# A change to a kernel

A Trainium2 kernel in Tile. Each change is traced through the code before it is run; then its result is given, and at the end why.

## The inputs

From the reference program:

~~~python
D_MODEL = 1024
BATCH = 1
SEQ = 1024
DEPTH = 1
DEC_BATCH = 1
DEC_SEQ = 32
PAST_LEN = 512
CHUNK = 64
HEAD_DIM = 64
N_HEADS_A = 8
BAND_CHUNKS_A = 8
REACH_A = BAND_CHUNKS_A * CHUNK
REL_CLIP_A = 128
N_HEADS_B = 8
N_KV_B = 2
GROUP_B = N_HEADS_B // N_KV_B
WINDOW_B = 128
BAND_CHUNKS_B = WINDOW_B // CHUNK
REACH_B = BAND_CHUNKS_B * CHUNK
N_BUCKETS = 32
T5_MAX_DIST = 128
WIDTH_A = N_HEADS_A * HEAD_DIM
WIDTH_B = N_HEADS_B * HEAD_DIM
KV_WIDTH_B = N_KV_B * HEAD_DIM
MIX_WIDTH = WIDTH_A + WIDTH_B
IN_WIDTH = 3 * WIDTH_A + WIDTH_B + 2 * KV_WIDTH_B
SPLITS = (WIDTH_A, 2 * WIDTH_A, 3 * WIDTH_A, 3 * WIDTH_A + WIDTH_B, 3 * WIDTH_A + WIDTH_B + KV_WIDTH_B)
D_FF = 2816
N_MOD = 9
FFN_RES = 0.5
EPS = 1e-6
SCALE = HEAD_DIM ** -0.5
NEG_INF = -1e30
kernel_name = "hybrid_streaming_encoder_step"
_drawn_inputs = setup_inputs
def setup_inputs(seed: int = 0) -> dict:
    key = jax.random.key(seed)
    ks = iter(jax.random.split(key, 32))
    def nrm(shape, s):
        return jax.random.normal(next(ks), shape, jnp.float32) * s
    la, lb = min(REACH_A, PAST_LEN), min(REACH_B, PAST_LEN)
    return {
        "x_prompt": nrm((BATCH, SEQ, D_MODEL), 1.0),
        "x_sample": nrm((DEC_BATCH, DEC_SEQ, D_MODEL), 1.0),
        "cache_a_k": nrm((DEPTH, DEC_BATCH, la, N_HEADS_A, HEAD_DIM), 1.0),
        "cache_a_v": nrm((DEPTH, DEC_BATCH, la, N_HEADS_A, HEAD_DIM), 1.0),
        "cache_b_k": nrm((DEPTH, DEC_BATCH, lb, N_KV_B, HEAD_DIM), 1.0),
        "cache_b_v": nrm((DEPTH, DEC_BATCH, lb, N_KV_B, HEAD_DIM), 1.0),
        "c_prompt": nrm((BATCH, D_MODEL), 1.0),
        "c_sample": nrm((DEC_BATCH, D_MODEL), 1.0),
        "w_mod": nrm((DEPTH, D_MODEL, N_MOD * D_MODEL), D_MODEL ** -0.5),
        "b_mod": nrm((DEPTH, N_MOD * D_MODEL), 0.02),
        "norm_gains": 1.0 + nrm((DEPTH, 6, D_MODEL), 0.05),
        "w1_gate": nrm((DEPTH, D_MODEL, D_FF), D_MODEL ** -0.5),
        "w1_up": nrm((DEPTH, D_MODEL, D_FF), D_MODEL ** -0.5),
        "w1_down": nrm((DEPTH, D_FF, D_MODEL), D_FF ** -0.5),
        "w_in": nrm((DEPTH, D_MODEL, IN_WIDTH), D_MODEL ** -0.5),
        "w_out": nrm((DEPTH, MIX_WIDTH, D_MODEL), MIX_WIDTH ** -0.5),
        "group_gains": 1.0 + nrm((DEPTH, MIX_WIDTH), 0.05),
        "rel_bias_a": nrm((DEPTH, N_HEADS_A, 2 * REL_CLIP_A + 1), 0.2),
        "t5_bias_table": nrm((N_HEADS_B, N_BUCKETS), 0.2),
        "sinks_b": nrm((DEPTH, N_HEADS_B), 1.0),
        "w2_gate": nrm((DEPTH, D_MODEL, D_FF), D_MODEL ** -0.5),
        "w2_up": nrm((DEPTH, D_MODEL, D_FF), D_MODEL ** -0.5),
        "w2_down": nrm((DEPTH, D_FF, D_MODEL), D_FF ** -0.5),
    }
def setup_inputs(seed=0):
    import zlib
    import numpy as np
    out = dict(_drawn_inputs(seed))
    spreads = {}
    factors = {'sinks_b': 8.0}
    for name, (base, spread) in spreads.items():
        noise = np.random.default_rng([zlib.crc32(name.encode()), seed]).standard_normal(out[name].shape)
        drawn = base * np.exp(spread * noise) if base else spread * noise
        out[name] = __import__('jax').numpy.asarray(drawn.astype(out[name].dtype))
    for name, factor in factors.items():
        out[name] = (out[name] * factor).astype(out[name].dtype)
    return out
~~~

## The kernel

This version passes the check below. Parts that the changes do not touch are left out, as marked.

~~~python
from contextlib import ExitStack
import concourse.bass as bass
import concourse.tile as tile
from concourse import mybir
from concourse._compat import with_exitstack
F32 = mybir.dt.float32
F32R = mybir.dt.float32r
I32 = mybir.dt.int32
AF = mybir.ActivationFunctionType
OP = mybir.AluOpType
AX = mybir.AxisListType
PSUM = bass.MemoryType.PSUM
# ... lines 13 to 53 left out
PLAIN = 6
# ... lines 55 to 74 left out
def encoder_step(ctx: ExitStack, tc, x_prompt, x_sample, cache_a_k, cache_a_v, cache_b_k, cache_b_v,
# ... lines 76 to 82 left out
    hpool = ctx.enter_context(tc.tile_pool(name="hpool", bufs=5))
# ... lines 84 to 92 left out
        for tag, bufs in sizes.items():
# ... lines 94 to 103 left out
        return hpool.tile(shape, dt, name=name, tag="h")
# ... lines 105 to 116 left out
    def load_x(tb):
        t0, w = TB[tb]
        n = w // 128
        if tb < 2:
            X = upool.tile([128, 3, D], F32, name="X", tag="u", bufs=6)
        else:
            X = upool.tile([128, 2, D], F32, name="X2", tag="v", bufs=3)
        dma.dma_start(X, x_prompt[0, t0:t0 + 128 * n].rearrange("(c p) d -> p c d", p=128))
        xs = None
        if w % 128:
            xs = t_tile("r", [128, D], "raw", F32)
            dma.dma_start(xs[:DEC], x_sample[0])
        return X, xs
    XIN = {}
    if XFIRST:
        XIN[0] = load_x(0)
    jp = consts.tile([128, 128], I32, name="jp")
    ge.iota(jp, pattern=[[1, 128]], base=0, channel_multiplier=-1)
    ident = consts.tile([128, 128], F32, name="ident")
    ve.tensor_scalar(ident, jp, 0.0, None, op0=OP.is_equal)
    ones = consts.tile([128, 1], F32, name="ones")
    ve.memset(ones, 1.0)
    stage = s_tile([128, 128], "stage")
    dma.dma_start(stage[0:72], b_mod[0].rearrange("(r c) -> r c", c=128))
    dma.dma_start(stage[72:120], norm_gains[0].rearrange("g (r c) -> (g r) c", c=128))
    dma.dma_start(stage[120:128], group_gains[0].rearrange("(r c) -> r c", c=128))
    cst_s = s_tile([16, 128], "cst_s")
    dma.dma_start(cst_s[0:8], c_prompt[0].rearrange("(r c) -> r c", c=128))
    dma.dma_start(cst_s[8:16], c_sample[0].rearrange("(r c) -> r c", c=128))
    cp = pc("cp")
    te.transpose(cp[:, :128], stage, ident)
    te.transpose(cp[:, 128:144], cst_s, ident[:16, :16])
    cst = consts.tile([128, 128], F32, name="cst")
    ve.tensor_copy(cst, cp[:, :128])
    csil = consts.tile([128, KT, 32], F32, name="csil")
    ve.memset(csil, 0.0)
    for j in range(2):
        ae.activation(csil[:, :, j], cp[:, 128 + 8 * j:136 + 8 * j], AF.Silu)
    modT = consts.tile([128, 2, 72], F32, name="modT")
    acoef = consts.tile([128, 3, 2, KT], F32, name="acoef")
    gcoef = consts.tile([128, 3, 2, KT], F32, name="gcoef")
    def gain(i):
        return cst[:, 72 + 8 * i:80 + 8 * i]
    def mod_chunk(n):
        raws, k = [], 0
        for tag, nk in MODS[n]:
            r = t_tile(tag, [128, nk, 512], "wm")
            for i in range(0, nk, 3):
                e = min(nk, i + 3)
                dma.dma_start(r[:, i:e], w_mod[0, 128 * (k + i):128 * (k + e), 512 * n:512 * (n + 1)]
                              .rearrange("(k p) n -> p k n", p=128))
            raws += [r[:, i, :] for i in range(nk)]
            k += nk
        pm = p1("pm")
        for kk in range(2):
            for g in range(4):
                k = 2 * g + kk
                te.matmul(pm[32 * g:32 * g + 32, :], csil[:, k, :], raws[k],
                          start=kk == 0, stop=kk == 1)
        mr = h_tile([128, 512], "mr")
        ae.activation(mr, pm, AF.Copy)
        pt = p1("pmt", (128, 4, 128))
        for b in range(4):
            te.transpose(pt[:, b, :], mr[:, 128 * b:128 * b + 128], ident)
        cs = slice(4 * n, 4 * n + 4)
        ve.tensor_reduce(modT[:, :, cs], pt.rearrange("p b (g j) -> p j b g", g=4)[:, 0:2],
                         axis=AX.X, op=OP.add)
        coefs(4 * n, 4 * n + 4)
    def coefs(first, last):
        for seg in range(first // 8, (last + 7) // 8):
            lo, hi = max(first, 8 * seg), min(last, 8 * seg + 8)
            cs, ks, n = slice(lo, hi), slice(lo - 8 * seg, hi - 8 * seg), hi - lo
            ve.tensor_tensor(modT[:, :, cs], modT[:, :, cs],
                             cst[:, None, cs].to_broadcast([128, 2, n]), op=OP.add)
            sub, kind = divmod(seg, 3)
            if kind == 1:
                ve.scalar_tensor_tensor(acoef[:, sub, :, ks], modT[:, :, cs], 1.0,
                                        gain(2 * sub)[:, None, ks].to_broadcast([128, 2, n]),
                                        op0=OP.add, op1=OP.mult)
            elif kind == 2:
# ... lines 197 to 203 stand in the diff
        def fetch(i):
            if i < len(pieces):
                c0, g = pieces[i]
                w = 128 * min(3, last - c0)
                r = tiles[i] = h_tile([128, 2, 384], "wma")[:, :, :w]
                dma.dma_start(r, w_mod[0, 256 * g:256 * (g + 1), 128 * c0:128 * c0 + w]
                              .rearrange("(k p) n -> p k n", p=128))
        fetch(0)
        for i, (c0, g) in enumerate(pieces):
            n = min(3, last - c0)
            if g == 0:
                acc = [s_tile([128, 384], "macc")[:, :128 * n] for _ in range(2)]
            if i not in tiles:
# ... lines 217 to 224 stand in the diff
                for j in range(2):
                    c = csil[:, k, j:j + 1]
                    if k == 0:
                        ae.activation(acc[j], r[:, kk], AF.Copy, scale=c)
                    else:
                        ve.scalar_tensor_tensor(acc[j], r[:, kk], c, acc[j], op0=OP.mult, op1=OP.add)
                yield
            if g == 3:
                yield
                yield
                for j in range(2):
                    pt = pc("pmt", (128, 4, 128))[:, :n]
                    for b in range(n):
                        te.transpose(pt[:, b, :], acc[j][:, 128 * b:128 * b + 128], ident)
                    ve.tensor_reduce(modT[:, j, c0:c0 + n], pt, axis=AX.X, op=OP.add)
                    if j:
                        coefs(c0, c0 + n)
                    yield
    def mod_and_bias():
        bias = bias_rows()
        for _ in range(3):
            next(bias)
            yield
        for n, _ in enumerate(mod_all(16, 64)):
            if n % 4 == 3:
                next(bias, None)
            yield
        for _ in bias:
            yield
    ub = {}
    def bias_rows():
        ta = s_tile([8, 257], "ta")
        dma.dma_start(ta, rel_bias_a[0])
        ua = s_tile([8, 384], "ua")
        ve.memset(ua[:, 0:128], 0.0)
        ve.tensor_scalar(ua[:, 128:384], ta[:, 0:256], ta[:, 0:1], None, op0=OP.subtract)
        tt = s_tile([8, 32], "tt")
        dma.dma_start(tt, t5_bias_table)
        yield
        ubt = s_tile([8, 384], "ubt")
        for lo, hi, b in T5_RANGES:
            ve.tensor_copy(ubt[:, lo + 255:hi + 256], tt[:, b:b + 1].to_broadcast([8, hi - lo + 1]))
        ve.memset(ubt[:, 383:384], 0.0)
        rows = {}
        for kind, u in (("A", ua), ("B", ubt)):
            rows[kind] = dram.tile([8, 384], F32, name="rows_" + kind)
            dma.dma_start(rows[kind], u)
            ub[kind] = dram.tile([8, 128, 384], F32, name="skew_" + kind)
        yield
        for kind in "BA":
            for h in range(8):
                yield
                dma.dma_start(ub[kind][h], rows[kind][h:h + 1, :].to_broadcast([128, 384]))
                yield
        sk = consts.tile([128, 8], F32, name="sk")
        dma.dma_start(sk, bass.AP(tensor=sinks_b.tensor, offset=sinks_b.offset, ap=[[0, 128], [1, 8]]))
        sks = consts.tile([64, 4], F32, name="sks")
        for h in range(2):
            dma.dma_start(sks[32 * h:32 * h + 32], bass.AP(tensor=sinks_b.tensor, offset=sinks_b.offset + h,
                                                          ap=[[0, 32], [2, 4]]))
        nsk = consts.tile([128, 8], F32, name="nsk")
        ve.tensor_scalar(nsk, sk, -1.0, None, op0=OP.mult)
        ub["sk"], ub["sks"], ub["nsk"] = sk, sks, nsk
    def bias_tiles(kind, p, b):
        bs = s_tile([64, 160], "bias_s")
        t = ub[kind][:, :, :]
        off = t.offset + 2 * p * 128 * 384 + (128 if kind == "A" else 127)
        dma.dma_start(b, bass.AP(tensor=t.tensor, offset=off, ap=[[383, 128], [128 * 384, 2], [1, 256]]))
        for h in range(2):
            dma.dma_start(bs[32 * h:32 * h + 32], bass.AP(tensor=t.tensor, offset=off + h * 128 * 384,
                                                          ap=[[383, 32], [1, 160]]))
        ve.memset(b[0:64, :, 192:256], NEG)
        if kind == "B":
            ve.memset(b[64:128, :, 0:64], NEG)
        return bs
    def split_w(src):
        r = t_tile("r", [128, 8, 128], "raw", F32)
        dma.dma_start(r, src)
        w = t_tile("w", [128, 2, 8, 128], "w", F32R)
        ae.activation(w[:, 0], r, AF.Copy)
# ... lines 305 to 472 left out
    def begin(key, gen, first=False):
# ... lines 474 to 477 left out
    def need(key):
        while key not in done:
            step(1)
    def between(f, tb, j, H, bank=None):
        yield from resid(f, tb, j, bank)
        dma.dma_start(xs_dram[j + 1][tb], f)
        yield from norm_h(f, tb, j + 1, H, 0, bank)
    deferred = []
    def flush():
        while deferred:
            deferred.pop(0)()
    def pair_of(src, at=None):
        w = at if at is not None else t_tile("w", [128, 2, 4, 128], "w", F32R)
        ae.activation(w[:, 0], src, AF.Copy)
        deferred.append(lambda: ve.tensor_tensor(w[:, 1], src, w[:, 0], op=OP.subtract))
        return w[:, 0], w[:, 1]
    class Mat:
        def __init__(self, wm, gi):
            self.r = []
            for d in range(2):
                r = t_tile("r", [128, 4, 256], "raw")
                dma.dma_start(r, wm[0, 512 * d:512 * d + 512, 256 * gi:256 * gi + 256]
                              .rearrange("(k p) n -> p k n", p=128))
                self.r.append(r)
            self.a = {f"A{f + 1}{d + 1}": self.r[d][:, :, 128 * f:128 * f + 128] for f in range(2) for d in range(2)}
            self.done, self.places = {}, []
        def of(self, name):
            a = self.a
            if name not in a:
                x, y, op = {"S1": ("A21", "A22", OP.add), "S2": ("S1", "A11", OP.subtract),
                            "S3": ("A11", "A21", OP.subtract), "S4": ("A12", "S2", OP.subtract)}[name]
                x, y = self.of(x), self.of(y)
                a[name] = h_tile([128, 4, 128], "ws")
                ve.tensor_tensor(a[name], x, y, op=op)
            return a[name]
        def begin(self, name):
            if name not in self.done:
                self.done[name] = pair_of(self.of(name), self.places.pop(0) if self.places else None)
        def split(self, name):
            self.begin(name)
            flush()
            return self.done[name]
    class Rows:
        def __init__(self, wm, gi, whole):
            self.raw, self.w, self.whole = [], {}, {}
            for ff in (2 * gi, 2 * gi + 1):
                r = t_tile("r", [128, KT, 128], "raw")
                dma.dma_start(r, wm[0, 128 * ff:128 * ff + 128, :].rearrange("p (k n) -> p k n", n=128))
                self.raw.append(r)
            if whole:
                self.whole = {q: t_tile("ux", [128, 2, 2, 4, 128], "wd", F32R) for q in range(2)}
        def begin(self, q, hf):
            if (q, hf) not in self.w:
                at = self.whole[q][:, hf] if self.whole else None
                self.w[q, hf] = pair_of(self.raw[q][:, 4 * hf:4 * hf + 4], at)
    def product(ps, w, x, first, last):
        n = len(x[0])
        for k in range(n):
            for q, (a, b) in enumerate(((0, 0), (0, 1), (1, 0))):
                te.matmul(ps, w[a][:, k, :], x[b][k], start=first and k == 0 and q == 0,
                          stop=last and k == n - 1 and q == 2, skip_group_check=True)
    def combos(H, out, tags, parts):
        def u(tag, name):
            if tag == "ux":
                return pools["ux"].tile([128, 2, 4, 384], F32R, name=name, tag="ux")
            return upool.tile([128, 2, 4, 384], F32R, name=name, tag="u", bufs=6)
        t = out.setdefault("tiles", {})
        tags = dict(tags)
        def cut(name, s, v):
            o = t[name]
            ae.activation(o[:, 0, s, :], v, AF.Copy)
            deferred.append(lambda: ve.tensor_tensor(o[:, 1, s, :], v, o[:, 0, s, :], op=OP.subtract))
        def whole(x, s):
            z = h_tile([128, 2, 384], "z")
            ve.tensor_tensor(z, x[:, 0, s, :].bitcast(F32), x[:, 1, s, :].bitcast(F32), op=OP.add)
            return z
        def give(name):
            out[name] = [[t[name][:, e, k, :] for k in range(4)] for e in range(2)]
        steps = (slice(0, 2), slice(2, 4))
        if 0 in parts:
            for name in ("T3", "T1", "T2"):
                t[name] = u(tags[name], name.lower())
            for s in steps:
                z11 = whole(H[1][2][1], s)
                z10 = whole(H[1][2][0], s)
                z00 = whole(H[0][2][0], s)
                yield
                ve.tensor_tensor(z11, z11, z10, op=OP.subtract)
                yield
                cut("T3", s, z11)
                ve.tensor_tensor(z10, z10, z00, op=OP.subtract)
                yield
                cut("T1", s, z10)
                ve.tensor_tensor(z00, z00, z11, op=OP.add)
                yield
                cut("T2", s, z00)
                yield
            for name in ("T3", "T1", "T2"):
                give(name)
        if 1 in parts:
            t["T4"] = u(tags["T4"], "t4")
            for s in steps:
                z01 = whole(H[0][2][1], s)
                for e in range(2):
                    ve.tensor_tensor(z01, z01, t["T2"][:, e, s, :].bitcast(F32), op=OP.subtract)
                yield
                cut("T4", s, z01)
                yield
            give("T4")
    def rounds(key):
        both, n = (0, 1, 2), NF // 2
        if key == "h3":
            return [(g, (tb,)) for tb in both for g in range(LEAD)] + [(g, both) for g in range(LEAD, n)]
        return [(g, (0, 1)) for g in range(LAST)] + [(g, both) for g in range(LAST, n)] + \
            [(g, (2,)) for g in range(LAST)]
    def paces(key, r, what, blocks, n):
# ... lines 594 to 600 stand in the diff
    def ffn(key, H, tags, F, facc, wg, wu, wd, key_out, after, behind):
        plan = rounds(key)
        begun = set()
        final = {tb: max(i for i, (g, t) in enumerate(plan) if tb in t) for tb in range(3)}
        T, sl, gs, loaded = {}, {}, {}, {}
        fast = {r for r, (g, t) in enumerate(plan) if len(t) == 3 and (key == "h3" or g >= PLAIN)}
        fixed = (min(fast), len(plan) - 1) if key == "h3" else (LAST, NF // 2)
        stages = []
        for r, (gi, blocks) in enumerate(plan):
            held = [stages.pop()] if r else []
            stages += [(r, "g"), *held, (r, "u"), (r, "d")]
        def load(i):
            if i >= len(stages) or stages[i] in loaded:
                return
            r, what = stages[i]
            gi, blocks = plan[r]
            if what == "d":
                loaded[r, what] = Rows(wd, gi, key == "h1" and len(blocks) == 1)
            else:
                loaded[r, what] = Mat((wg, wu)[what == "u"], gi)
        def ready(i, piece):
            if i >= len(stages):
                return
            load(i)
            m = loaded[stages[i]]
            if stages[i][1] == "d":
                m.begin(piece, 0)
            else:
                m.begin(("A11", "A12")[piece])
        def made(r, what, f, tb, src):
            w = TB[tb][1]
            if what == "g":
                if (r, f, tb) not in sl:
                    sl[r, f, tb] = s_tile([128, 384], "sl")[:, :w]
                ae.activation(sl[r, f, tb], src, AF.Silu)
                return
            v = sl[r, f, tb]
            g = gs[r, f, tb] = g_tile([128, 2, 384], "gg", F32R)
            ve.tensor_tensor(v, v, src, op=OP.mult)
            ae.activation(g[:, 0, :w], v, AF.Copy)
            deferred.append(lambda: ve.tensor_tensor(g[:, 1, :w], v, g[:, 0, :w], op=OP.subtract))
        def half(tb, d):
            return [e[4 * d:4 * d + 4] for e in H[tb][:2]]
        def plain(r, what, m, tbs, early):
            for d in range(2):
                m.begin(f"A1{d + 1}")
            todo, last = [(f, tb) for f in range(2) for tb in tbs], None
            flush()
            for n, (f, tb) in enumerate(todo):
                if f and tb == tbs[0]:
                    for d in range(2):
                        m.begin(f"A2{d + 1}")
                    flush()
                w = TB[tb][1]
                ps = p1("gate" if what == "g" else "up")
                for d in range(2):
                    product(ps[:, :w], m.done[f"A{f + 1}{d + 1}"], half(tb, d), d == 0, d == 1)
                    if len(tbs) == 1 and f == 0:
                        m.begin(f"A2{d + 1}")
                    elif len(tbs) == 1:
                        early(d)
                if len(tbs) > 1:
                    k = n - f * len(tbs)
                    if k < 2:
                        early(k) if f else m.begin(f"A2{k + 1}")
                if last:
                    made(r, what, *last)
                flush()
                last = f, tb, ps[:, :w]
                step(paces(key, r, what, tbs, n))
            made(r, what, *last)
        def strassen(r, what, m, early):
            w, w2 = 384, TB[2][1]
            B = {"B11": half(0, 0), "B21": half(0, 1), "B22": half(1, 1)}
            banks, v = {}, {}
            def bank(name):
                if name not in banks:
                    if name in "01":
                        t = p2("g2")
                        banks["0"], banks["1"] = t[:, 0, :w2], t[:, 1, :w2]
# ... lines 681 to 683 left out
            def temp(name, f, tb):
                v[name] = s_tile([128, 384], "sl" if what == "g" else "ut")
                if what == "g":
# ... lines 687 to 690 left out
            def after_product(name):
                if name == "A12":
                    made(r, what, 0, 0, banks["a"])
                elif name == "S2":
                    plus(temp("u", 0, 1), "b", "s")
                elif name == "S3":
                    plus(v["s"], "b", "s")
                    plus(temp("c", 1, 1), "d", "s")
                    made(r, what, 1, 1, v["c"])
                elif name == "A22":
                    plus(v["s"], "e", "s")
                    made(r, what, 1, 0, v["s"])
                elif name == "A21":
                    made(r, what, 0, 2, banks["0"])
                    made(r, what, 1, 2, banks["1"])
                elif name == "S4":
                    plus(v["u"], "d", "u")
                    made(r, what, 0, 1, v["u"])
            names = [x[0] for x in STRASSEN]
            for n, (name, x, at, blk2) in enumerate(STRASSEN):
                w_ = m.done[name]
                if x == "T4" and x not in T:
                    need((key, x))
                    flush()
                if x:
                    product(bank(at), w_, B.get(x) or T[x], name in ("A11", "S2", "S1", "A22"), True)
                if blk2:
                    f, d = int(name[1]) - 1, int(name[2]) - 1
                    product(bank(str(f)), w_, half(2, d), name in ("A11", "A22"), True)
                if n == 0:
                    ae.activation(temp("s", 1, 0), banks["a"], AF.Copy)
                if n < 6:
                    m.begin(names[n + 2])
                else:
                    early(n - 6)
                if n:
                    after_product(names[n - 1])
                flush()
                if n < 5:
                    m.of(names[n + 3])
                step(paces(key, r, what, (0, 1, 2), n))
            after_product(names[-1])
        owns, ends = {}, []
        def down(r, tb, m, mp, n):
            w = TB[tb][1]
            if mp == 0:
                owns[tb] = tb not in begun
                begun.add(tb)
                if owns[tb]:
                    F[tb] = facc(tb)
                if r == final[tb]:
                    if tb == (1 if key == "h3" else 2):
                        finish()
                    owns[tb, "own"] = marked((key_out, tb), after(tb))
            ps = p2("dn")
            for s in range(2):
                k = 2 * mp + s
                for q in range(2):
                    g, (h, l) = gs[r, q, tb], m.w[q, k // 4]
                    te.matmul(ps[:, s, :w], h[:, k % 4, :], g[:, 0, :w], start=q == 0, stop=False)
                    te.matmul(ps[:, s, :w], h[:, k % 4, :], g[:, 1, :w], start=False, stop=False)
                    te.matmul(ps[:, s, :w], l[:, k % 4, :], g[:, 0, :w], start=False, stop=q == 1)
            o = F[tb][:, 2 * mp:2 * mp + 2, :]
            if owns[tb]:
                ae.activation(o, ps[:, :, :w], AF.Copy)
            else:
                ve.tensor_tensor(o, ps[:, :, :w], o, op=OP.add)
            if r == final[tb]:
                next(owns[tb, "own"])
            if key == "h3" and r == final[tb] or len(plan[r][1]) == 1 or r == 0:
                step(1)
            elif r != final[tb]:
                step(int(n in ((3, 6, 7, 8, 9) if len(plan[r][1]) == 3 else (2, 3, 5, 6))))
            if r == final[tb] and mp == KT // 2 - 1:
                side.insert(sum(x in ends for x in side) if key == "h1" else len(side), owns[tb, "own"])
                ends.append(owns[tb, "own"])
        load(0)
        yield
        load(1)
        yield
        if key == "h3":
            begin((key, 2), between(F2[2], 2, 1, H3))
        steady = ExitStack()
        for i, (r, what) in enumerate(stages):
            gi, blocks = plan[r]
            if key == "h1" and (r, what) == (0, "u"):
                continue
            if what != "d":
                for tb in blocks if r else ():
                    need((key, tb))
            if (r, what) == (min(fast), "g"):
                need((key, "T"))
# ... lines 783 to 790 stand in the diff
                flush()
                steady.close()
            load(i)
            m = loaded[r, what]
            if what == "d":
                load(i + 1)
                ending = any(r == final[tb] for tb in blocks)
                todo = [(tb, mp) for tb in blocks for mp in range(4)] if ending else \
                    [(tb, mp) for h in range(2) for tb in blocks for mp in (2 * h, 2 * h + 1)]
                for q in range(2):
                    m.begin(q, 0)
                for n, (tb, mp) in enumerate(todo):
                    flush()
                    if n < 2:
                        m.begin(n, 1)
                    if n >= len(todo) - 2:
                        ready(i + 1, n - len(todo) + 2)
                    down(r, tb, m, mp, n)
            elif key == "h1" and r == 0:
                mu = loaded[r, "u"]
                mu.places = wide() + [t_tile("r", [128, 2, 4, 128], "w", F32R)]
                for tb in blocks:
                    need((key, tb))
                    last = tb == blocks[-1]
                    plain(r, "g", m, [tb], lambda k: None)
                    plain(r, "u", mu, [tb], lambda k, last=last: last and ready(i + 2, k))
            elif r in fast:
                load(i + 1)
                for name in ("A11", "A12"):
                    m.begin(name)
                strassen(r, what, m, lambda k: ready(i + 1, k))
            else:
                load(i + 1)
                flush()
                if what == "g" and r == (PLAIN - 1 if key == "h1" else 2 * LEAD):
                    begin((key, "T"), combos(H, T, tags, (0,) if key == "h1" else (0, 1)), first=key == "h1")
                plain(r, what, m, blocks, lambda k: ready(i + 1, k))
            if what == "u" or key == "h1" and (r, what) == (0, "g"):
                behind(r, gi)
        flush()
    def wide():
        t = upool.tile([128, 3, 2, 4, 128], F32R, name="wu", tag="u", bufs=6)
        return [t[:, i] for i in range(3)]
    XT, H1 = [None] * 3, [None] * 3
    def transpose_x(tb, X, xs):
        xt = XT[tb] = u_tile(tb, "xt", F32)
        for i, (t, c0, n) in enumerate(token_tiles(tb)):
            src = xs if t == SEQ else X[:, i, :]
            pt = p2("pt", (128, KT, 128))
            for k in range(KT):
                te.transpose(pt[:, k, :n], src[:n, 128 * k:128 * k + 128], ident[:n, :n])
            for hf in range(2):
                (ae.copy if hf else ve.tensor_copy)(xt[:, 4 * hf:4 * hf + 4, c0:c0 + n], pt[:, 4 * hf:4 * hf + 4, :n])
            yield
    def start(tb):
        if tb not in XIN:
            XIN[tb] = load_x(tb)
        yield from transpose_x(tb, *XIN[tb])
        yield from norm_h(XT[tb], tb, 0, H1, 0 if tb else 4)
        if tb == 2:
            for t in range(3):
                dma.dma_start(xs_dram[0][t], XT[t])
    F1 = [None] * 3
    H2, H3 = [None] * 3, [None] * 3
    def mod_rest(r, gi):
        if r == 0:
            in_order.close()
            begin("mod", mod_and_bias())
    ffn1 = ffn("h1", H1, (("T3", "ux"), ("T1", "u"), ("T2", "ux"), ("T4", "u")), F1, lambda tb: u_tile(tb, "facc", F32),
               w1_gate, w1_up, w1_down, "h2", lambda tb: between(F1[tb], tb, 0, H2, p1 if tb == 1 else pc), mod_rest)
    first = start(0)
    for o in START:
        if o == "x":
            next(first)
        elif o == "n":
            for said in first:
                if said == "ahead":
                    break
        elif o == "w":
            next(ffn1)
# ... lines 871 to 875 left out
    for tb in range(3):
        begin(("h1", tb), start(tb) if tb else first)
# ... lines 878 to 1263 left out
    tiles, opens = [], {}
    for kind, p in [("B", p) for p in range(4)] + [("A", 0), ("A", 1)]:
        opens[len(tiles)] = [(kind, p)]
        tiles.append(TileS(kind, p))
        tiles += [(TileB if kind == "B" else TileA)(p, i) for i in range(8)]
    for _, p, i in sorted((i + LAG * (p - 2) + (0 if i < 0 else 0), p, i) for p in (2, 3) for i in range(-1, 8)):
        if i < 0:
            opens[len(tiles)] = [("A", p)]
        tiles.append(TileA(p, i) if i >= 0 else TileS("A", p))
    whole = [max(n for n, t in enumerate(tiles) if isinstance(t, TileA) and t.i // 3 == tb) for tb in range(3)]
# ... lines 1274 to 1276 left out
        for i, (key, load, run_) in enumerate(units):
# ... lines 1278 to 1333 left out
    N = len(tiles)
# ... lines 1335 to 1346 left out
        for key in opens.get(n, []):
# ... lines 1348 to 1362 left out
        at = max(-1, t - lead(t))
        todo += [(at, 0, t, 0), (at, 1, t, 1)]
    todo.sort()
    def scores(n, half):
        while todo and todo[0][:2] <= (n, half):
# ... lines 1368 to 1370 left out
            tiles[t].qk(h)
            if h == 0 and t + 1 < N and isinstance(tiles[t + 1], (TileA, TileB)):
                tiles[t + 1].pre()
    with tc.manual_schedule(engines={mybir.EngineType.PE}) if MANUAL else ExitStack():
# ... lines 1375 to 1380 left out
        for n in range(N):
# ... lines 1382 to 1398 left out
            for half in range(2):
                scores(n, half)
                tiles[n].tr(half)
                if half == 0 and n:
                    tiles[n - 1].av()
# ... lines 1404 to 1410 left out
    tiles[N - 1].av()
# ... lines 1412 to 1488 left out
~~~

## The check

Each version is built for the chip and then run in the instruction-level simulator with its race detector on. The run must end, and the outputs must be finite and agree with the reference within bounds. A version can fail by a data race, a semaphore race, a deadlock, NaN or inf, wrong values, a read of memory that it has not written, or a refusal by the build. The simulator fills memory that was never written with NaN and refuses most reads of bytes that still belong to an earlier tile. Tile gives a tile its slot at its first write; tiles of one tag take their slots in the order in which the code first writes them, while other ready work may be reordered; a deadlock over slots is found when the kernel is built.

## Change 1, to the kernel above

~~~diff
--- before.py
+++ after.py
@@ -197,7 +197,7 @@
                 ve.scalar_tensor_tensor(gcoef[:, sub, :, ks], modT[:, :, cs], 1.0 if sub == 1 else 0.5,
                                         gain(2 * sub + 1)[:, None, ks].to_broadcast([128, 2, n]),
                                         op0=OP.mult, op1=OP.mult)
-    scant = [False]
+    depth = [2]
     def mod_all(first, last):
         pieces = [(c0, g) for c0 in range(first, last, 3) for g in range(4)]
         tiles = {}
@@ -217,8 +217,9 @@
                 fetch(i)
                 yield
                 yield
-            if not scant[0]:
-                fetch(i + 1)
+            for j in range(i + 1, i + 1 + depth[0]):
+                if j not in tiles:
+                    fetch(j)
             r = tiles.pop(i)
             for kk in range(2):
                 k = 2 * g + kk
@@ -594,7 +595,7 @@
         if r == 0 or len(blocks) == 1:
             return 6 if key == "h3" else 5
         if key == "h1" and r < PLAIN:
-            return (3 if len(blocks) == 2 else 2) if what == "g" else 1
+            return 3 if what == "g" else 2
         return int(what == "g" and (n not in (1, 4) or (key, r) == ("h1", PLAIN)))
     STRASSEN = [("A11", "B11", "a", 2), ("A12", "B21", "a", 2), ("S2", "T2", "b", 0), ("S1", "T1", "d", 0),
                 ("S3", "T3", "b", 0), ("A22", "T4", "e", 2), ("A21", None, None, 2), ("S4", "B22", "d", 0)]
@@ -783,8 +784,8 @@
                 flush()
                 if key == "h1":
                     begin((key, "T4"), combos(H, T, tags, (1,)), first=True)
-            if key == "h1" and (r, what) in ((PLAIN - 1, "g"), (PLAIN, "u")):
-                scant[0] = what == "g"
+            if key == "h1" and (r, what) in ((PLAIN - 2, "u"), (PLAIN - 1, "g"), (PLAIN, "u")):
+                depth[0] = int(r == PLAIN)
             if (r, what) == (fixed[0], "g"):
                 steady.enter_context(tc.manual_schedule(engines=INLINE))
             if (r, what) == (fixed[1], "u" if key == "h3" else "g"):
~~~

### Trace

**Step 1. The diff, hunk by hunk.**
- Hunk 1: `scant = [False]` becomes `depth = [2]`, a Python cell read by `mod_all`.
- Hunk 2: `fetch(i + 1)` becomes a loop over `range(i + 1, i + 1 + depth[0])`, guarded by `if j not in tiles`. It touches the `wma` tiles of `hpool`, tag "h", `bufs=5`, and their DMAs.
- Hunk 3: `paces` for "h1" with `r < PLAIN` gives 3 for a gate and 2 for an up, instead of 3 or 2 and 1. It moves where the side generators run.
- Hunk 4: the switch now fires at `(PLAIN - 2, "u")`, `(PLAIN - 1, "g")` and `(PLAIN, "u")`, storing `int(r == PLAIN)`, so 0, 0, 1.

No new engine instruction, operand, shape or PSUM bank appears.

**Step 2. Does the new loop fetch every piece once, and read only fetched ones?** `mod_all(16, 64)` has c0 = 16, 19, ..., 61, which is 16 values with 4 groups each: 64 pieces.
- i = 0: tile 0 comes from `fetch(0)`; j = 1, 2 are fetched; 0 is popped.
- i = 1: j = 2 is present, j = 3 is fetched, 1 is popped.
- i = 30 at depth 2: 31 is present, 32 is fetched.
- At depth 0 the range is empty. Tiles fetched earlier are still popped in turn, and then `if i not in tiles` leads to `fetch(i)` before the pop.
- At depth 1 after depth 0: j = i + 1 only.
- i = 63: j = 64 and 65 fall out at `if i < len(pieces)`, leaving the dictionary alone.

Every j exceeds i, so no popped piece is fetched again. Each `r` is written by its own DMA before `r = tiles.pop(i)`. The width uses the piece's own c0: 61 gives min(3, 3) = 3 columns, w = 384, which fits the tile.

**Step 3. Does depth 2 overfill the five "h" slots in the early rounds?** A tile holds its slot from first write to last reader. After the fetches of piece i the live ones are i, i+1 and i+2: three. The tile of i - 1 had its last read at kk = 1, before these fetches. The other printed users of the tag are `mr`, `ws` and `z`. `ws` needs an S name, used only by `strassen`, hence from r = 6. `z` belongs to `combos`, begun at `r == PLAIN - 1`. `mr` belongs to `mod_chunk`, and lives inside one call. Three of five are taken in rounds 0 to 4 by what is printed. The body of `norm_h` is left out; the item `("h1", 2)` is begun before "mod".

**Step 4. When does the depth drop, in stage order?** The list pops the last down and puts it behind the next gate, so near PLAIN = 6 it reads (4,g), (3,d), (4,u), (5,g), (4,d), (5,u), (6,g), (5,d), (6,u). Depth is 2 until (4,u), 0 from there through (5,d), and 1 from (6,u).

The `combos` part 0 starts at (5,g) with `first=True`, so it may freeze "mod" with whatever it holds. How much can be left? (4,u) is `plain` with at least two blocks, so at least 4 passes of `step(2)`: 8 resumes. The worst start is after kk = 0 of a g == 3 piece, with i+1 and i+2 fetched. Resume 1 does kk = 1; resumes 2 and 3 are the two bare yields; 4 and 5 the two reductions; 6 and 7 consume i+1; 8 does kk = 0 of i+2. One `wma` is live. With three blocks there are 12 resumes, and a depth-0 fetch again leaves at most one. This assumes "mod" is the item stepped; the body of `step` is left out.

**Step 5. Does the faster pace in (5,g) make the z tiles collide?** Each slice of `combos` takes `z11`, `z10`, `z00`, and `cut` defers a read of its source. If nothing flushed inside `step(3)`, the sixth resume would write three new z tiles while the deferred reads of `z10` and `z00` were pending: 5, plus one `wma` gives 6 of 5. That would be a deadlock at build.

Does `step` flush? Its body is left out, but another printed place bears on it. For "h3" at `r == 2 * LEAD`, a single-block round, `combos` with parts (0, 1) begins and `paces` returns 6 both before and after the change. Without a flush within the six resumes, all of `z11`, `z10`, `z00` would be pending when three more are written, 6 of 5 with no `wma` at all. That version is stated to pass, so either `step` flushes or another side item absorbs those resumes. The first is the simpler reading, since `need((key, 2))` has just finished the item begun before.

With a flush per resume, slice 2 starts with three z tiles and at most one `wma`: 4 of 5. Before the change the frozen prefetch could be two (r and i+1), giving 5, so this spot becomes looser. The suspicion is not wholly closed, as the deciding lines are unseen.

**Step 6. The Strassen rounds.** At (6,g), n = 0 calls `m.begin("S2")`, which writes S1 and S2. S1 is cut and flushed at n = 1, then `m.of("S3")` writes S3 beside S2. At n = 4 S4 is written from S2, and S3's last read, the flush at n = 2, is past. So two `ws` are live. `combos` part 1 holds one `z01`, and depth 0 holds one `wma`: 4 of 5. At (6,u) T4 is already needed (`need((key, x))` for "A22" in the gate), so 2 `ws` + 2 `wma` = 4. From here depth 1 equals the old behaviour. Two `wma` ahead at this point would have made 5, still within the pool.

**Step 7. Does the pace break another order?** `macc` still holds two stage tiles at a time over four pieces, as any phase of "mod" did before; `acc[j]` is written by `ae.activation` at k = 0 before `scalar_tensor_tensor` reads it. The transposes stay after two yields, and Tile orders each through its tiles. "mod" has about 64·2 + 16·4 = 192 yields when prefetched. At depth 0 each piece costs two more, over (4,u) to (5,d). Each up now gives four to six more resumes in rounds 1 to 5, so `modT`, `gcoef` and `ub` are on balance written sooner in program order; later readers see them no later. `T5_RANGES` rows and skews keep their order within `bias_rows`.

**Step 8. DMA order.** The extra fetch goes to a tile with its own slot and tracked accesses. Completion order of DMAs is not assumed: the Trainium skill (DMA page) says two DMAs on one queue are not ordered, and only the completion semaphore says data has landed; Tile emits that wait at the reader of `r`. A reused slot waits for its previous readers in the same way.

**Step 9. Weighing.** The one failure that could be constructed is a slot deadlock on "h" around (5,g), through deferred reads under `step(3)`. It needs a `step` without flush, which sits badly with the unchanged pace of 6 in "h3". The riskiest new access is the `wma` fetched two ahead, closed by `depth[0] = int(r == PLAIN)` taking effect at `(PLAIN - 2, "u")`, a stage before the z tiles. The forecast is a pass, with the slot deadlock as the remaining risk.

Verdict before the run: it passes the check (chance of passing: 80 in 100).

### Result

The version deadlocked.

~~~text
DeadlockException: Deadlock detected!
Tile raw_3520 (needed by I-3521, InstDMACopy from kernel.py::500) is waiting for a slot of tag 'r' of pool 'f1r' (bufs=4); all of that tag's slots are held by raw_3089, raw_3091, raw_3322, raw_3324.
Tile z_3172 (needed by I-3173, InstTensorTensor from kernel.py::553) is waiting for a slot of tag 'h' of pool 'hpool' (bufs=5); all of that tag's slots are held by wma_3084, z_3127, z_3129, z_3168, z_3170.
If the tiles on a line above must be live at the same time, raise bufs= for their tag or give some of them another tag.
  line 1486, in kernel: with _tile.TileContext(nc, schedule_with_timeline_sim=True) as tc:
~~~

## Trying a fix

Step 5 built this deadlock and left it open: `z_3172` is its sixth "h" tile of five, the second `z00`. Beside `wma_3084` stand `z_3127` and `z_3129`, likely `z10` and `z00` with deferred subtracts, and the new `z_3168` and `z_3170`. The "r" line is likely a consequence. Pending subtracts must be issued before a slice takes tiles.

~~~diff
--- before.py
+++ after.py
@@ -560,4 +560,5 @@
                 t[name] = u(tags[name], name.lower())
             for s in steps:
+                flush()
                 z11 = whole(H[1][2][1], s)
                 z10 = whole(H[1][2][0], s)
@@ -579,4 +580,5 @@
             t["T4"] = u(tags["T4"], "t4")
             for s in steps:
+                flush()
                 z01 = whole(H[0][2][1], s)
                 for e in range(2):
~~~

With `flush()` ahead of each slice, every earlier z tile has its last read issued, so three z tiles and one `wma` take 4 of 5 slots. The same call guards `z01` in part 1. Each flushed subtract follows its ScalarE copy in program order, so no wait points forward. Left-out users of "h", or a later slot shortage under the faster pace that this deadlock hid, remain the risk; a pass is the likelier outcome. Chance of passing: 78 in 100.

The patched version passed the check.

The run confirms that the deadlock is gone with both `flush()` lines in; the patched version was not run on a chip. The patch cures the fault and keeps depth and paces, giving up only the deferral of pending subtracts past a slice's first sums. The flush before `z01` was not tested alone: two `ws`, one `wma` and two `z01` would fit the five slots, so that line may be more order than needed.

## Why change 1 failed

The deciding rule, from code and message: a slot stays held until its last reader, so where that reader cannot be moved ahead, it must not stand in the code behind a write that needs the slot. Pace 2 protected the earlier kernel, if (5,g) has three blocks: the flush in `plain` fell between resumes 4 and 5, leaving one old `z`. The late reads likely cannot overtake because of `manual_schedule(engines=INLINE)`; INLINE is not printed.

On a chip. The build stops while the instructions are being ordered, so no program exists and nothing reaches a chip.

The trace in hindsight. Step 5 built the failure and then argued it away. It assumed that `step` flushes because "h3" passes with pace 6. But its choice of two explanations was incomplete. For "h3" the printed `steady.enter_context` runs only at `min(fast)`, after the round `2 * LEAD`, so the late reads may have been free to move ahead there, though left-out lines could still fix their order.

Printed code pointed against a flush in `step`: `need` only calls `step(1)`, yet `strassen` writes `need((key, x))` followed by `flush()`, and `plain` calls `flush()` just before `step(paces(...))`. The patched version bears this out: a `flush()` inside the generator was enough.

The claim that the spot "becomes looser" is false too: it compared only `wma` counts and left out that the old pace, 2 with three blocks, left one old `z` instead of two. Step 9 repeated the dismissal. Step 4's count of at most one live `wma` agrees with the message.

To carry over. When a change raises how often a side generator is resumed between flushes, count the deferred readers pending at its next allocation and add the paused generator's tiles, without assuming that the resume itself flushes.
